# A change to a kernel

A Trainium2 kernel in Tile. Each change is traced through the code before it is run; then its result is given, and at the end why.

## The inputs

From the reference program:

~~~python
D_MODEL = 1024
BATCH = 1
SEQ = 256
DEPTH = 2
CHUNK = 64
HEAD_DIM = 64
N_HEADS_ATTN = 8
N_IDX_HEADS = 4
IDX_DIM = 64
TOPK_MAX = 256
Q_BLOCK = 64
N_HEADS_RET = 4
N_HEADS_MLSTM = 4
CONV_WIDTH = 4
ROPE_THETA = 10000.0
N_EXPERTS = 16
N_GROUPS = 4
EXPERTS_PER_GROUP = N_EXPERTS // N_GROUPS
TOP_K_EXPERTS = 2
D_FF_EXPERT = 256
LN_EPS = 1e-5
MIX_ATTN = N_HEADS_ATTN * HEAD_DIM
MIX_RET = N_HEADS_RET * HEAD_DIM
MIX_MLSTM = N_HEADS_MLSTM * HEAD_DIM
D_MIX = MIX_ATTN + MIX_RET + MIX_MLSTM
DEEPNORM_ALPHA = (2.0 * DEPTH) ** 0.25
DEEPNORM_BETA = (8.0 * DEPTH) ** -0.25
SPLIT_SIZES = (
    MIX_ATTN, MIX_ATTN, MIX_ATTN,
    N_IDX_HEADS * IDX_DIM, IDX_DIM, N_IDX_HEADS,
    MIX_RET, MIX_RET, MIX_RET, MIX_RET,
    MIX_MLSTM, MIX_MLSTM, MIX_MLSTM, MIX_MLSTM,
    N_HEADS_MLSTM, N_HEADS_MLSTM,
)
IN_PROJ_WIDTH = sum(SPLIT_SIZES)
SPLIT_OFFSETS = tuple(int(v) for v in np.cumsum((0,) + SPLIT_SIZES)[:-1])
SPLIT_POINTS = SPLIT_OFFSETS[1:]
~~~

The reference program's inputs, by name, type and shape:

~~~text
x: float32 [1, 256, 1024]
c: float32 [1, 1024]
positions: int32 [1, 256]
w_ada: float32 [2, 1024, 6144]
b_ada: float32 [2, 6144]
w_in: float32 [2, 1024, 3916]
i_bias: float32 [2, 4]
f_bias: float32 [2, 4]
conv_w: float32 [2, 4, 512]
conv_b: float32 [2, 512]
w_out: float32 [2, 1024, 1024]
ln_mix_g: float32 [2, 1024]
ln_mix_b: float32 [2, 1024]
w_router: float32 [1024, 16]
b_router: float32 [16]
w_gate: float32 [2, 16, 1024, 256]
w_up: float32 [2, 16, 1024, 256]
w_down: float32 [2, 16, 256, 1024]
ln_ffn_g: float32 [2, 1024]
ln_ffn_b: float32 [2, 1024]
~~~

## The kernel

This version passes the check below. Parts that the changes do not touch are left out, as marked.

~~~python
import math
from contextlib import ExitStack, nullcontext
import numpy as np
import concourse.bass as bass
import concourse.tile as tile
from concourse import mybir
from concourse.bass import ds
F32 = mybir.dt.float32
F32R = mybir.dt.float32r
BF = mybir.dt.bfloat16
I32 = mybir.dt.int32
U32 = mybir.dt.uint32
AF = mybir.ActivationFunctionType
OP = mybir.AluOpType
AX = mybir.AxisListType
P = 128
T = 256
D = 1024
KD = D // P
L = 2
E = 16
CAP = 64
EPS = 1e-5
ALPHA = (2.0 * L) ** 0.25
NEG = -1e30
HIDDEN = -3.0e38
TAKEN = -3.3e38
BEST = 3.0e38
WIDX = 332
WIN = (WIDX,) + (512,) * 7
AHEAD = 22
AHEAD_SPLIT = 400
NORM_FIRST = 4
DIRECT = 6
AHEADP = ((3, 5), (3, 5))
SP = ((3,), (3,))
DNS = ((7,), ())
LATE_ROWS = (False, True)
LATER = [{2: [(0, 5)], 6: [(0, 9), (1, 0), (1, 2)], 3: [(0, 6), (0, 7)], 5: [(0, 8)], 7: [(1, 3), (1, 1)], 1: [(0, 4)]}, {2: [(1, 5), (1, 8)], 6: [(1, 10), (1, 7), (1, 6)], 7: [(1, 9)]}]
EARLY = [[], [(1, 4)]]
LAST = [[(0, 10), (0, 11)], [(1, 11)]]
POOLED = [(1, 5), (0, 6), (0, 7)]
SLOT = {"ring": 1024, "X": 2048, "H": 2048, "O": 2048, "S": 2048, "P": 1024,
        "w": 512, "rope": 512, "sg": 512, "e": 512, "a": 512, "h": 256, "g0": 1024, "g1": 1024, "row": 1024}
BUFS = {"ring": 9, "X": 1, "H": 3, "O": 2, "S": 3, "P": 6,
        "w": 8, "rope": 4, "sg": 3, "e": 3, "a": 3, "h": 3, "g0": 1, "g1": 1, "row": 2}
BANKS = {"mm": 4, "s": 2, "t": 2}
PAR = {}
# ... lines 49 to 54 left out
NPAR = _n
W_OUT_ORDER = (6, 7, 4, 5, 0, 1, 2, 3)
class Stream:
    def __init__(self, nc, make, ahead):
        self.nc, self.make, self.ahead = nc, make, ahead
        self.src, self.index, self.tiles, self.at, self.stop = [], {}, {}, 0, None
    def add(self, key, ap, parts=4, tag="ring", which=None):
        n = ap.shape[-1] // parts
        for i in which or range(parts):
            self.index[key + (i,)] = len(self.src)
            self.src.append((key + (i,), ap[:, i * n:(i + 1) * n], tag))
    def advance(self, n):
        while self.at < min(n, len(self.src)):
            key, ap, tag = self.src[self.at]
            t = self.make(tag)
            w = ap.shape[-1]
            self.last = self.nc.sync.dma_start(t[:, :w], ap)
            self.tiles[key] = t
            self.at += 1
    def tile(self, key, k):
        if k == 0:
            self.two = self.get(key)
        return self.two
    def get(self, key):
        i = self.index[key]
        self.advance(min(i + 1 + self.ahead, self.stop or len(self.src)))
        return self.tiles.pop(key)
def trunk(tc, x_tok, x_chn, par, pos, rows, b_ada, w_ada, w_idx, w_in, w_out, w_gu, w_dn, out):
    with ExitStack() as ctx:
        _trunk(ctx, tc, x_tok, x_chn, par, pos, rows, b_ada, w_ada, w_idx, w_in, w_out, w_gu, w_dn, out)
def _trunk(ctx, tc, x_tok, x_chn, par, pos, rows, b_ada, w_ada, w_idx, w_in, w_out, w_gu, w_dn, out):
    nc = tc.nc
    V, A, G, PE = nc.vector, nc.scalar, nc.gpsimd, nc.tensor
    cst = ctx.enter_context(tc.tile_pool(name="cst", bufs=1))
    wk = ctx.enter_context(tc.tile_pool(name="wk", bufs=1))
    pools = {k: ctx.enter_context(tc.tile_pool(name="sb_" + k, bufs=n)) for k, n in BUFS.items()}
    banks = {k: ctx.enter_context(tc.tile_pool(name="ps_" + k, bufs=n, space=bass.MemoryType.PSUM)) for k, n in BANKS.items()}
    dram = ctx.enter_context(tc.tile_pool(name="dram", bufs=1, space=bass.MemoryType.DRAM))
    table = [dram.tile([DIRECT * P + 1, D], F32, name=f"table{l}") for l in range(L)]
    def ps(tag):
        return banks[tag].tile([P, 512], F32, name="ps_" + tag, tag=tag)
    def sb(tag, dt=F32):
        return pools[tag].tile([P, SLOT[tag]], dt, name="sb_" + tag, tag=tag)
    st = Stream(nc, sb, AHEAD)
    def chunk(l, n):
        return w_idx[l] if n == 0 else w_in[l, n - 1]
    def norm_rows(i):
        for j in range(2):
            st.add(("row", i, j), rows[2 * i + j, None, :].to_broadcast([P, D]), 1, "row")
    for l in range(L):
        if l == 0:
            st.add(("ada", l, 0), w_ada[l, 0])
            for i in range(4):
                if i < 3:
                    st.add(("ada", l, i + 1), w_ada[l, i + 1])
                for n in (0, 1):
                    st.add(("in", l, n), chunk(l, n), which=(i,))
        for la, na in EARLY[l]:
            st.add(("ada", la, na), w_ada[la, na])
        for n in range(8):
            if l or n > 1:
                st.add(("in", l, n), chunk(l, n))
            for la, na in LATER[l].get(n, ()):
                st.add(("ada", la, na), w_ada[la, na])
        norm_rows(2 * l)
        for n, which in ((0, (0, 1)), (1, (0, 1)), (0, (2,)), (1, (2,)), (0, (3,)), (1, (3,))):
            st.add(("out", l, n), w_out[l, n], which=which)
        for la, na in LAST[l]:
            st.add(("ada", la, na), w_ada[la, na])
        st.add(("gu", l, 0), w_gu[l, 0], 8, which=range(6))
        st.add(("dn", l, 0), w_dn[l, 0], 4, "P")
        st.add(("gu2", l, 1), w_gu[l, 1], 4, "S", range(2))
        st.add(("gu", l, 1), w_gu[l, 1], 8, which=(4, 5, 6))
        st.add(("dn", l, 1), w_dn[l, 1], 4, "P", (0, 1))
        st.add(("gu", l, 1), w_gu[l, 1], 8, "g0", which=(7,))
        st.add(("gu4", l, 0), w_gu[l, 0], 16, "w", range(12, 16))
        st.add(("gu2", l, 2), w_gu[l, 2], 4, "O", (0,))
        st.add(("gu", l, 2), w_gu[l, 2], 8, which=range(2, 6))
        st.add(("dn", l, 1), w_dn[l, 1], 4, "P", (2, 3))
        st.add(("gu", l, 2), w_gu[l, 2], 8, which=(6, 7))
        for p in range(2, E // 2):
            if p in SP[l]:
                st.add(("gu", l, p), w_gu[l, p], 8, which=range(2))
                st.add(("gu2", l, p), w_gu[l, p], 4, "S", (2,))
                st.add(("gu", l, p), w_gu[l, p], 8, which=(2, 3, 6, 7))
            elif p > 2:
                st.add(("gu", l, p), w_gu[l, p], 8)
            if p in DNS[l]:
                st.add(("dn", l, p), w_dn[l, p], 4, "P", (0, 1))
                st.add(("dn2", l, p), w_dn[l, p], 2, "S", (1,))
            else:
                st.add(("dn", l, p), w_dn[l, p], 4, "P")
            if p == 4:
                norm_rows(2 * l + 1)
    posi = cst.tile([P, 2], I32, name="posi")
    A.dma_start(posi, pos)
    pr = cst.tile([P, NPAR], F32, name="pr")
    nc.sync.dma_start(pr, par)
    xT = sb("H")
    st.advance(4)
    for i in range(4):
        nc.sync.dma_start(xT[:, i * 512:(i + 1) * 512], x_chn[:, i * 512:(i + 1) * 512])
        st.advance((8, 10, 12, 14)[i])
    def par_(k):
        return pr[:, PAR[k]]
    def act(o, i, f, bias=0.0, scale=1.0, accum=None):
        if accum is None:
            return A.activation(o, i, f, bias=bias, scale=scale)
        return A.activation(o, i, f, bias=bias, scale=scale, accum_out=accum)
    cact = cst.tile([P, KD], F32, name="cact")
    ce = cst.tile([P, 8], F32, name="ce")
# ... lines 166 to 170 left out
    rowz = cst.tile([P, 6, 256], F32, name="rowz")
# ... lines 172 to 176 left out
    bada = cst.tile([P, L, 8, 4], F32, name="bada")
    V.tensor_copy(bada, par_("bada").rearrange("p (l n j) -> p l n j", l=L, n=8))
    V.tensor_scalar(bada[:, :, :, 2:4], bada[:, :, :, 2:4], 1.0, None, op0=OP.add)
    ident = cst.tile([P, P], F32, name="ident")
# ... lines 181 to 183 left out
    ones = cst.tile([P, 1], F32, name="ones")
    V.memset(ones, 1.0)
    identb = cst.tile([P, P], BF, name="identb")
    V.tensor_copy(identb, ident)
    onesb = cst.tile([P, P], BF, name="onesb")
    V.memset(onesb, 1.0)
    blk = cst.tile([P, P], F32, name="blk")
# ... lines 191 to 193 left out
    cen = cst.tile([P, P], F32, name="cen")
    V.tensor_sub(cen, ident, blk)
    epsc = cst.tile([P, 1], F32, name="epsc")
    V.memset(epsc, EPS)
    unit = cst.tile([P, 2], F32, name="unit")
# ... lines 199 to 201 left out
    trin = cst.tile([P, P], BF, name="trin")
# ... lines 203 to 206 left out
    below = cst.tile([P, P], BF, name="below")
# ... lines 208 to 210 left out
    vis0 = cst.tile([P, 128], F32, name="vis0")
    V.memset(vis0, 0.0)
    V.memset(vis0[0:64, 64:128], HIDDEN)
    vis1 = cst.tile([P, 256], F32, name="vis1")
# ... lines 215 to 217 left out
    quad = cst.tile([P, 1], F32, name="quad")
    V.tensor_reduce(quad, ident.rearrange("p (g r) -> p g r", g=4)[:, :, 0], axis=AX.X, op=OP.add)
    sel16 = cst.tile([P, E], F32, name="sel16")
    V.tensor_reduce(sel16, ident.rearrange("p (g e) -> p e g", g=4)[:, 0:E, :], axis=AX.X, op=OP.add)
    iota64 = cst.tile([P, CAP], F32, name="iota64")
    G.iota(iota64, pattern=[[1, CAP]], base=1, channel_multiplier=0, allow_small_or_imprecise_dtypes=True)
    row0 = cst.tile([P, 2 * DIRECT], F32, name="row0")
    G.iota(row0, pattern=[[CAP, 2 * DIRECT]], base=0, channel_multiplier=0, allow_small_or_imprecise_dtypes=True)
    pidx = cst.tile([P, 1], F32, name="pidx")
    G.iota(pidx, pattern=[[0, 1]], base=1, channel_multiplier=1, allow_small_or_imprecise_dtypes=True)
    V.tensor_scalar(pidx[64:128, :], pidx[64:128, :], -64.0, None, op0=OP.add)
    hm = cst.tile([P, 4], F32, name="hm")
# ... lines 230 to 234 left out
    ropec = cst.tile([P, 2, 32], F32, name="ropec")
    ropes = cst.tile([P, 2, 32], F32, name="ropes")
    posf = cst.tile([P, 2], F32, name="posf")
    ang = sb("rope")[:, 0:64].rearrange("p (t f) -> p t f", t=2)
    kk = sb("rope")[:, 0:64].rearrange("p (t f) -> p t f", t=2)
# ... lines 240 to 243 left out
    MAGIC = 12582912.0
# ... lines 245 to 251 left out
    PI = 3.1415925
# ... lines 253 to 258 left out
    dec = cst.tile([P, 4, 256], F32, name="dec")
    rel = sb("e")[:, 0:256]
    G.iota(rel, pattern=[[1, 256]], base=0, channel_multiplier=-1, allow_small_or_imprecise_dtypes=True)
    lg8 = cst.tile([P, 1], F32, name="lg8")
# ... lines 263 to 269 left out
    identr = cst.tile([P, P], F32R, name="identr")
    V.tensor_copy(identr, ident)
    rankz = cst.tile([P, 256], BF, name="rankz")
# ... lines 273 to 279 left out
    modc = [cst.tile([P, 4, 8], F32, name=f"modc{l}") for l in range(L)]
    g1 = [[None, None] for _ in range(L)]
    def brow_of(l, n):
        half, kind = divmod(n, 6)
        r, c = divmod(4 * l + 2 * half + kind - 4, 3)
        return 32 * r + 32, brow[:, c, :]
    def ada_half(pa, l, n, i, bias=False):
        w = [st.get(("ada", l, n, i + j)) for j in range(2)]
        for g in range(4):
            k = 2 * i + g
            PE.matmul(pa[32 * g:32 * g + 32, :], cact[:, k:k + 1].to_broadcast([P, 32]), w[g // 2][:, (g % 2) * 512:(g % 2) * 512 + 512],
                      start=(i == 0), stop=(i == 2), tile_position=(0, 32 * g))
        if bias and i == 0:
            r, b = brow_of(l, n)
            PE.matmul(pa[0:32, :], ident[:, r:r + 1].to_broadcast([P, 32]), b, start=False, stop=False, tile_position=(0, 0))
    def ada_sums(l, n, tag, bias=False):
        pa = ps(tag)
        for i in (0, 2):
            ada_half(pa, l, n, i, bias)
        return pa
    def ada(l, n, tag="t"):
        a = sb("a")
        (V.tensor_copy if n < 4 and l == 0 else A.copy)(a, ada_sums(l, n, tag))
        modulation(l, n, a, quad, tag)
    pending = []
    def ada_pool(l, n):
        a = sb("a")
        for i in range(4):
            w = st.get(("ada", l, n, i))
            for j in range(2):
                k = 2 * i + j
                q = w[:, j * 512:(j + 1) * 512]
                o = a if k == 0 else q
                act(o, q, AF.Copy, scale=cact[:, k:k + 1])
                if k:
                    G.tensor_tensor(a, a, q, op=OP.add)
        return a
    def modulation(l, n, a, sel, tag, biased=False, after=None):
        half, kind = divmod(n, 6)
        pb = ps(tag)
        if kind > 3:
            kind -= 4
            if kind == 0:
                g1[l][half] = sb(f"g{half}")
            o = slice(kind * 512, kind * 512 + 512)
            if not biased:
                r, b = brow_of(l, n)
                V.tensor_tensor(a[r:r + 1, :], a[r:r + 1, :], b[r:r + 1, :], op=OP.add)
            with tc.issue_after(after.ins) if after else nullcontext():
                PE.matmul(pb, sel.to_broadcast([P, P]), a, start=True, stop=True)
            if half:
                act(g1[l][half][:, o], pb, AF.Identity, bias=unit[:, 0:1], scale=1.0 / ALPHA)
            else:
                act(g1[l][half][:, o], pb, AF.Identity, bias=ones)
        else:
            if sel is quad:
                for j in range(4):
                    PE.transpose(pb[:, j * P:(j + 1) * P], a[:, j * P:(j + 1) * P], ident)
                m = wk.tile([P, 4], F32, name="mod", tag="mod", bufs=2)
                V.tensor_reduce(m, pb.rearrange("p (j g r) -> p j g r", j=4, g=4)[:, :, :, 0], axis=AX.X, op=OP.add)
            else:
                m = pb[:, 0:4]
                for j in range(4):
                    PE.matmul(pb[:, j:j + 1], a[:, j * P:(j + 1) * P], sel, start=True, stop=True)
            V.tensor_tensor(modc[l][:, 2 * half:2 * half + 2, 2 * kind:2 * kind + 2], m.rearrange("p (s k) -> p s k", s=2),
                            bada[:, l, 4 * half + kind, :].rearrange("p (s k) -> p s k", s=2), op=OP.add)
    def split(hi, lo, src):
        A.copy(hi, src)
        V.tensor_tensor(lo, src, hi.bitcast(F32), op=OP.subtract)
    def wsplit(src, after=None):
        n = src.shape[-1]
        hi, lo = sb("w", F32R)[:, :n], sb("w", F32R)[:, :n]
        if after is not None:
            with tc.issue_after(normeda[min(after, 1)].ins):
                A.copy(hi, src)
            with tc.issue_after(normed.ins if after else lstat.last.ins):
                V.tensor_tensor(lo, src, hi.bitcast(F32), op=OP.subtract)
            return hi, lo
        with tc.high_priority(offset=AHEAD_SPLIT):
            split(hi, lo, src)
        return hi, lo
    def three(o, a, b, start, stop):
        PE.matmul(o, a[0], b[0], start=start, stop=False)
        PE.matmul(o, a[1], b[0], start=False, stop=False)
        return PE.matmul(o, a[0], b[1], start=False, stop=stop)
    def lstat(parts, eps=epsc):
        bs = wk.tile([P, 2, 6], F32, name="bs", tag="bs", bufs=2)
        for i, q in enumerate(parts):
            V.bn_stats(bs[:, i, :], q)
        mv = wk.tile([P, 2], F32, name="mv", tag="mv", bufs=2)
        lstat.last = V.bn_aggr(mv, bs)
        rs = wk.tile([P, 1], F32, name="rs", tag="rs", bufs=2)
        act(rs, mv[:, 1:2], AF.Ln, bias=eps)
        act(rs, rs, AF.Exp, scale=-0.5)
        return mv, rs
    def shift(m, rs):
        mr = wk.tile([P, 1], F32, name="mr", tag="mr", bufs=2)
        G.tensor_scalar(mr, m[:, 0:1], rs, -1.0, op0=OP.mult, op1=OP.mult)
        return mr
    def affine_rows(dst, xn, i, add=False):
        t = [st.get(("row", i, j, 0)) for j in range(2)]
        for c0 in (0, 512):
            for tt in range(2):
                o = slice(tt * D + c0, tt * D + c0 + 512)
                q = (xn if add else dst)[:, o]
                G.tensor_tensor(q, xn[:, o], t[0][:, c0:c0 + 512], op=OP.mult)
                G.tensor_tensor(q, q, t[1][:, c0:c0 + 512], op=OP.add)
                if add:
                    G.tensor_tensor(dst[:, o], dst[:, o], q, op=OP.add)
    def projections(l, hT, inputs=None):
        hv = [t.rearrange("p (k t) -> p k t", k=KD) for t in hT]
        def blocks(n, q=range(4)):
            for i in q:
                w = st.get(("in", l, n, i))
                for k in range(2):
                    yield 2 * i + k, w[:, k * WIN[n]:(k + 1) * WIN[n]]
        def rows_part(k, w, tiles, shared=False):
            for tt in range(2):
                three(tiles[tt], [h[:, k, tt * P:(tt + 1) * P] for h in hv], w, k == 0 and not (shared and tt),
                      k == KD - 1 and not (shared and tt == 0))
        def cols_part(k, w, tiles):
            for j, t in enumerate(tiles):
                three(t, [x[:, j * P:(j + 1) * P] for x in w], [h[:, k, :] for h in hv], k == 0 and j % 2 == 0,
                      k == KD - 1 and j % 2 == 1)
        def rows_proj(n, tiles):
            for k, w in blocks(n):
                rows_part(k, wsplit(w, k if n == 0 and k < NORM_FIRST else None), tiles)
            behind(n)
        def mixed_proj(n, rows, cols):
            for k, w in blocks(n):
                w = wsplit(w)
                rows_part(k, [x[:, 0:256] for x in w], rows, True)
                cols_part(k, [x[:, 256:512] for x in w], cols)
            behind(n)
        def behind(n):
            if l == 0 and n == 5:
                with tc.issue_after(st.last.ins):
                    nc.sync.dma_start(xres, x_tok)
            while pending:
                modulation(*pending.pop(0), ones, "t")
            for la, na in LATER[l].get(n, ()):
                if (la, na) in POOLED:
                    pending.append((la, na, ada_pool(la, na)))
                else:
                    ada(la, na)
        def rope(src, dst, nh, tt):
            cb = ropec[:, tt, None, :].to_broadcast([P, 2 * nh, 32])
            sn = ropes[:, tt, None, :].to_broadcast([P, 2 * nh, 32])
            r1, r2 = sb("rope"), sb("rope")
# ... lines 429 to 437 left out
        oT = [sb("O", F32R), sb("O", F32R)]
# ... lines 439 to 453 left out
        iwm = wk.tile([P, 2, 12], F32, name="iwm", tag="iwm")
        kq = sb("S")
# ... lines 456 to 460 left out
            iq = sb("rope")
# ... lines 462 to 470 left out
        for tt in range(2):
            n = P * (tt + 1)
            sc = wk.tile([P, n], F32, name=f"sc{tt}", tag=f"sc{tt}")
            rl = sb("P")[:, :4 * n].rearrange("p (h s) -> p h s", h=4)
# ... lines 475 to 483 left out
            m8 = wk.tile([P, 8], F32, name=f"m8{tt}", tag=f"m8{tt}")
# ... lines 485 to 490 left out
        aqT = sb("S")[:, 0:1024].rearrange("p (j t) -> p j t", j=4)
# ... lines 492 to 497 left out
                q = sb("rope")
# ... lines 499 to 504 left out
        pTs = [[sb("P")[:, 0:768].rearrange("p (h t) -> p h t", h=2) for _ in range(2)] for _ in range(2)]
        for tt in range(2):
            n = P * (tt + 1)
            per = 512 // n
            mx = wk.tile([P, 8], F32, name="mx", tag="mx", bufs=2)
            sm = wk.tile([P, 8], F32, name="sm", tag="sm", bufs=2)
# ... lines 511 to 517 left out
                    sg = sb("sg")
# ... lines 519 to 544 left out
        fx, fa, fs = (sb("rope")[0:4, 0:256] for _ in range(3))
# ... lines 546 to 561 left out
        acol = wk.tile([P, 2, 4], F32, name="acol", tag="acol")
        V.tensor_scalar(acol, pc[:, 0:256].rearrange("p (t h) -> p t h", t=2)[:, :, 0:4], lg8, None, op0=OP.add)
        wT = [sb("P")[:, 0:768].rearrange("p (h t) -> p h t", h=2) for _ in range(2)]
        wT = [wT[h // 2][:, h % 2, :] for h in range(4)]
        em = sb("sg")
# ... lines 567 to 584 left out
        cvs = sb("H").rearrange("p (i j t) -> p i j t", i=2, j=4)
        cv, sg = cvs[:, 0], cvs[:, 1]
        mq = sb("S")
# ... lines 588 to 591 left out
            def tap(i):
                o = PAR["conv_w"].start + l * 16 + j * 4 + i
                return pr[:, o:o + 1]
# ... lines 595 to 599 left out
        act(sg, cv, AF.Exp, scale=-1.0)
        act(sg, sg, AF.Ln, bias=ones)
        act(sg, sg, AF.Exp, scale=-1.0)
        V.tensor_tensor(mqk, sg, cv, op=OP.mult)
        def scores(q, k):
            for j in range(2):
                pq = [ps("s") for _ in range(2)]
                for k0, q0, o in ((0, 0, slice(0, 256)), (128, 128, slice(256, 384))):
                    for s, r in enumerate((slice(0, 64), slice(64, 128))):
                        PE.matmul(pq[s][:, o], k[r, j, k0:k0 + 128], q[r, j, q0:256], start=True, stop=True, tile_position=(64 * s, 0))
                for s in range(2):
                    yield 2 * j + s, pq[s]
# ... lines 612 to 622 left out
        def causal_out(o, lhs, rhs):
            for j in range(2):
                for c0, c1, r0, kt, a, b in ((0, 128, 0, 0, True, True), (128, 256, 128, 0, True, False), (128, 256, 256, 1, False, True)):
                    for s in range(2):
                        PE.matmul(o[s * 64:s * 64 + 64, j * 256 + c0:j * 256 + c1], lhs(kt, 2 * j + s),
                                  rhs[2 * j + s][:, r0:r0 + 128], start=a, stop=b, tile_position=(0, 64 * s))
# ... lines 629 to 640 left out
        PE.matmul(pcn, cen, em, start=True, stop=True)
        def head_rstd(src):
            sq = sb("e")
            act(sq, src, AF.Square)
            pvv = ps("s")
            PE.matmul(pvv, blk, sq, start=True, stop=True)
            act(sq, pvv, AF.Ln, bias=epsc)
            act(sq, sq, AF.Exp, scale=-0.5)
            return sq
        def out_split(o0, nb, src):
            hi, lo = (o[:, o0:o0 + nb, :] for o in ov)
            s3 = src.rearrange("p (k t) -> p k t", k=nb)
            A.copy(hi, s3)
            V.tensor_tensor(lo, s3, hi.bitcast(F32), op=OP.subtract)
# ... lines 655 to 659 left out
        rq = sb("S")
        rqk = rq[:, 0:1024].rearrange("p (h t) -> p h t", h=4)
        for tt in range(2):
            q = sb("rope")
# ... lines 664 to 668 left out
        sdb = sb("S")
# ... lines 670 to 678 left out
        for tt in range(2):
            v3 = pv[tt].rearrange("p (h d) -> p h d", h=4)
            mu = wk.tile([P, 4], F32, name="mu", tag="mu", bufs=2)
# ... lines 682 to 689 left out
        py = ps("s")
        causal_out(py, lambda kt, h: rv[:, kt, h * 64:(h + 1) * 64], sd)
        rstd = head_rstd(py)
        V.tensor_tensor(rstd, py, rstd, op=OP.mult)
# ... lines 694 to 697 left out
        av = sb("S")[:, 0:1024].rearrange("p (t d) -> p t d", t=2)
# ... lines 699 to 710 left out
    def residual(z, x, p, tt, n):
        o = slice(tt * D + n * 512, tt * D + n * 512 + 512)
        V.scalar_tensor_tensor(z[:, o], x[:, o], ALPHA, p[tt][n], op0=OP.mult, op1=OP.add)
        return z[:, o]
    def make_aff(gcol, bcol, sc, sh, name):
        gp = wk.tile([P, 8], F32, name=name + "g", tag=name + "g")
        bp = wk.tile([P, 8], F32, name=name + "b", tag=name + "b")
        V.tensor_tensor(gp, gcol, sc, op=OP.mult)
        V.tensor_tensor(bp, bcol, sc, op=OP.mult)
        V.tensor_tensor(bp, bp, sh, op=OP.add)
        return gp, bp
    def transposed(xn, tt, k):
        pt = ps("t")
        for j in range(4):
            PE.transpose(pt[:, j * P:(j + 1) * P], xn[:, tt * D + (k + j) * P:tt * D + (k + j + 1) * P], ident)
        return pt
    xn = None
    for l in range(L):
        sh, sc = modc[l][:, 0, :], modc[l][:, 1, :]
        hT = [sb("H", F32R), sb("H", F32R)]
        def inputs(i):
            ada(0, i)
            for k in (2 * i, 2 * i + 1):
                h = sb("h")
                V.tensor_scalar(h, xT[:, k * 256:(k + 1) * 256], sc[:, k:k + 1], sh[:, k:k + 1], op0=OP.mult, op1=OP.add)
                split(hT[0][:, k * 256:(k + 1) * 256], hT[1][:, k * 256:(k + 1) * 256], h)
        if l == 0:
            xres = sb("X")
        else:
# ... lines 740 to 759 left out
            for la, na in EARLY[l]:
                a = sb("a")
                with tc.issue_after(moved.ins):
                    A.copy(a, sums)
                modulation(la, na, a, quad, "t", True)
            xres = sb("X")
            affine_rows(xres, xn, 2 * l - 1)
        oT = projections(l, hT, inputs)
        while pending:
            modulation(*pending.pop(0), ones, "t")
        st.stop = st.index[("gu4", l, 0, 15)] + 1
        ov = [t.rearrange("p (k t) -> p k t", k=KD) for t in oT]
        pd = [[None, None], [None, None]]
        xn = z = sb("H")
        def out_part(tt, n, j, w):
            return three(pd[tt][n], [o[:, W_OUT_ORDER[j], tt * P:(tt + 1) * P] for o in ov], w, j == 0, j == KD - 1)
        def out_w(n, j):
            if j % 2 == 0:
                out_w.w = st.get(("out", l, n, j // 2))
                for i in range(2):
                    q = out_w.w[:, i * 512:(i + 1) * 512]
                    with tc.high_priority(offset=AHEAD_SPLIT):
                        G.tensor_tensor(q, q, g1[l][0][:, n * 512:(n + 1) * 512], op=OP.mult)
            return wsplit(out_w.w[:, (j % 2) * 512:(j % 2) * 512 + 512])
        for ns, js in (((0,), (0, 1, 2, 3)), ((1,), (0, 1, 2, 3)), ((0, 1), (4, 5))):
            for n in ns:
# ... lines 786 to 788 left out
                for j in js:
                    w = out_w(n, j)
                    for tt in range(2):
                        out_part(tt, n, j, w)
        ws = [(n, j, out_w(n, j)) for n in range(2) for j in (6, 7)]
        gp, bp = make_aff(par_("lnm_g")[:, l * 8:l * 8 + 8], par_("lnm_b")[:, l * 8:l * 8 + 8], modc[l][:, 3, :], modc[l][:, 2, :], "afff")
        wrg = wk.tile([P, KD, E], F32, name="wrg", tag="wrg")
        V.tensor_tensor(wrg, wr, gp[:, :, None].to_broadcast([P, KD, E]), op=OP.mult)
        pl = ps("s")
        for k in range(KD):
            PE.matmul(pl[:, 0:2 * E], bp[:, k:k + 1].to_broadcast([P, P]), wr[:, k, None, :].to_broadcast([P, 2, E]), start=(k == 0), stop=False)
        xh, xl = sb("H", F32R), sb("H", F32R)
        h2 = sb("O")
        h2v = h2.rearrange("p (t k x) -> p t k x", t=2, k=KD)
        last = None
        for tt in range(2):
            for n, j, w in ws:
# ... lines 806 to 827 left out
        sg = wk.tile([P, 2, E], F32, name="sig", tag="sig")
# ... lines 829 to 833 left out
        V.tensor_scalar(sg, sg, 1.0, None, op0=OP.add)
        V.reciprocal(sg, sg)
        bi = wk.tile([P, 2, E], F32, name="bi", tag="bi")
        V.tensor_tensor(bi, sg, par_("br")[:, None, :].to_broadcast([P, 2, E]), op=OP.add)
        b4 = bi.rearrange("p t (g x) -> p (t g) x", x=4)
        s6 = wk.tile([P, 8, 6], F32, name="s6", tag="s6")
# ... lines 840 to 843 left out
        gs = wk.tile([P, 2, 8], F32, name="gs", tag="gs")
        V.memset(gs, HIDDEN)
        V.tensor_reduce(gs[:, :, 0:4], s6.rearrange("p (t g) x -> p t g x", t=2), axis=AX.X, op=OP.max)
        top = wk.tile([P, 2, 8], F32, name="top", tag="top")
        V.memset(top, 3.0e38)
        cand = wk.tile([P, 2, E], F32, name="cand", tag="cand")
        sel = wk.tile([P, 2, E], F32, name="sel", tag="sel")
# ... lines 851 to 861 left out
        selb = wk.tile([P, 2, E], BF, name="selb", tag="selb")
        V.tensor_scalar(selb, cand, TAKEN, None, op0=OP.is_equal)
        V.tensor_scalar(sel, cand, TAKEN, None, op0=OP.is_equal)
        gate = wk.tile([P, 2, E], F32, name="gate", tag="gate")
        gsum = wk.tile([P, 2], F32, name="gsum", tag="gsum")
# ... lines 867 to 872 left out
        rank = wk.tile([P, 2, E], F32, name="rank", tag="rank")
        V.scalar_tensor_tensor(rank, pk[:, 0:2 * E].rearrange("p (t e) -> p t e", t=2), 1.0, sel, op0=OP.add, op1=OP.mult)
        most = wk.tile([P, 1], F32, name="most", tag="most")
        mosti = wk.tile([P, 1], I32, name="mosti", tag="mosti")
        V.tensor_reduce(most, pk[:, 2 * E:3 * E], axis=AX.X, op=OP.max)
        V.tensor_copy(mosti, most)
        oh = sb("O", F32R)
        ohv = oh.rearrange("p (t e s) -> p t e s", t=2, e=E)
        def one_hot(qs):
            for tt in range(2):
                for q in qs:
                    last = V.tensor_tensor(ohv[:, tt, 4 * q:4 * q + 4, :], iota64[:, None, :].to_broadcast([P, 4, CAP]),
                                    rank[:, tt, 4 * q:4 * q + 4, None].to_broadcast([P, 4, CAP]), op=OP.is_equal)
            return last
        one_hot((0,))
        V.tensor_tensor(gate, sg, sel, op=OP.mult)
        V.tensor_reduce(gsum, gate, axis=AX.X, op=OP.add)
        V.reciprocal(gsum, gsum)
        V.tensor_tensor(gate, gate, gsum[:, :, None].to_broadcast([P, 2, E]), op=OP.mult)
        count = nc.values_load(mosti[0:1, 0:1], min_val=0, max_val=T)
        xrow = sb("X")
        G.memset(xrow, 0.0)
        def overflow():
            fg = wk.tile([P, 2, E], F32, name="fg", tag="fg")
            V.tensor_scalar(fg, rank, float(CAP), None, op0=OP.is_gt)
            V.tensor_tensor(fg, fg, gate, op=OP.mult)
            fa = [[sb("a"), sb("a")], [sb("a"), sb("e")]]
            wt = [sb("w") for _ in range(4)]
            for k in range(KD):
                V.tensor_scalar(h2v[:, :, k, :], h2v[:, :, k, :], gp[:, k:k + 1], bp[:, k:k + 1], op0=OP.mult, op1=OP.add)
            for tt in range(2):
                for n in range(2):
                    V.memset(fa[tt][n], 0.0)
            with tc.For_i(0, E // 2, 1) as ip:
                for s in range(2):
                    pt = [ps("mm") for _ in range(2)]
                    for kh in range(2):
                        for k in range(4):
                            nc.sync.dma_start(wt[k], w_gu[l, ds(ip, 1), :, kh * 4096:(kh + 1) * 4096].rearrange("a p (q s k n) -> s q k (a p) n", q=2, s=2, k=2)[s, k // 2, k % 2])
                        for tt in range(2):
                            for k in range(4):
                                PE.matmul(pt[tt], h2v[:, tt, 4 * kh + k, :], wt[k],
                                          start=(kh == 0 and k == 0), stop=(kh == 1 and k == 3))
                    for k in range(4):
                        nc.sync.dma_start(wt[k], w_dn[l, ds(ip, 1)].rearrange("a p (n s k c) -> s n k (a p) c", n=2, s=2, k=2)[s, k // 2, k % 2])
                    for tt in range(2):
                        si = sb("rope")[:, 0:256]
                        act(si, pt[tt][:, 0:256], AF.Exp, scale=-1.0)
                        act(si, si, AF.Ln, bias=ones)
                        act(si, si, AF.Exp, scale=-1.0)
                        V.scalar_tensor_tensor(si, pt[tt][:, 0:256], fg[:, tt, s:s + 1], si, op0=OP.mult, op1=OP.mult)
                        V.tensor_tensor(si, pt[tt][:, 256:512], si, op=OP.mult)
                        ph = ps("t")
                        for j in range(2):
                            PE.transpose(ph[:, j * P:(j + 1) * P], si[:, j * P:(j + 1) * P], ident)
                        hd = sb("sg")[:, 0:256]
                        A.copy(hd, ph[:, 0:256])
                        for n in range(2):
                            po = ps("t")
                            for k in range(2):
                                PE.matmul(po, hd[:, k * P:(k + 1) * P], wt[2 * n + k],
                                          start=(k == 0), stop=(k == 1))
                            V.tensor_tensor(fa[tt][n], po, fa[tt][n], op=OP.add)
                nx = sb("e")[:, 0:2 * E].rearrange("p (t e) -> p t e", t=2)
                V.tensor_copy(nx, fg)
                V.tensor_copy(fg[:, :, 0:E - 2], nx[:, :, 2:E])
            for tt in range(2):
                for n in range(2):
                    o = slice(tt * D + n * 512, tt * D + (n + 1) * 512)
                    V.tensor_tensor(fa[tt][n], fa[tt][n], g1[l][1][:, n * 512:(n + 1) * 512], op=OP.mult)
                    V.tensor_tensor(xrow[:, o], fa[tt][n], xrow[:, o], op=OP.add)
        def gather(xg, q, k0):
# ... lines 945 to 951 left out
            for j in range(2):
# ... lines 953 to 956 left out
                else:
                    V.tensor_scalar(o, t, gp[:, k:k + 1], bp[:, k:k + 1], op0=OP.mult, op1=OP.add)
            return last
        xg = sb("S")
        gl = gather(xg, 0, 0)
        for (la, na), q in zip(LAST[l], pa):
            with tc.issue_after(ae.ins):
                a = sb("a")
                A.copy(a, q)
            modulation(la, na, a, quad, "mm", True, gl if na == 11 else None)
        with tc.If(count > CAP):
            overflow()
        st.stop = None
        hot = one_hot((1, 2, 3))
        prk = ps("t")
        for tt in range(2):
            PE.transpose(prk[0:E, tt * P:(tt + 1) * P], rank[:, tt, :], ident)
        V.tensor_copy(rankz[0:E, :], prk[0:E, 0:256])
        gx = wk.tile([P, 2, 8, 4], F32R, name="gx", tag="gx")
# ... lines 976 to 978 left out
        at = wk.tile([P, 2, 2 * DIRECT], F32, name="at", tag="at")
        has = wk.tile([P, 2, 2 * DIRECT], F32, name="has", tag="has")
        two = wk.tile([P, 2, 8], F32, name="two", tag="two")
        which = wk.tile([P, 2, 2], U32, name="which", tag="which")
# ... lines 983 to 989 left out
        def table_rows():
            for i in range(2):
                r = sb("H")
                for tt in range(2):
                    o = slice(tt * D, (tt + 1) * D)
                    G.indirect_dma_start(out=r[:, o], out_offset=None, in_=table[l],
                                         in_offset=bass.IndirectOffsetOnAxis(ap=which[:, tt, i:i + 1], axis=0),
                                         bounds_check=DIRECT * P, oob_is_err=False)
                    for c0 in (0, 512):
                        o = slice(tt * D + c0, tt * D + c0 + 512)
                        V.tensor_tensor(xrow[:, o], xrow[:, o], r[:, o], op=OP.add)
        def slot_gates():
            pgs = ps("t")
            for p in range(E // 2):
                for tt in range(2):
                    PE.matmul(pgs[:, 4 * p:4 * p + 4], oh[:, tt * D + p * P:tt * D + (p + 1) * P], gx[:, tt, p, :], start=(tt == 0), stop=(tt == 1))
            sgt = wk.tile([P, 8, 4], F32, name="sgt", tag="sgt")
            sgate = wk.tile([P, 8], F32, name="sgate", tag="sgate")
            V.tensor_tensor(sgt, pgs[:, 0:32].rearrange("p (x c) -> p x c", c=4), hm[:, None, :].to_broadcast([P, 8, 4]), op=OP.mult)
            V.tensor_reduce(sgate, sgt, axis=AX.X, op=OP.add)
            return sgate
        for p in range(E // 2):
            if l == L - 1 and p == 5:
                ends = [st.get(("row", 2 * L - 1, j, 0)) for j in range(2)]
            pgu = ps("s")
            if p and p % 2 == 0 and p - 1 not in AHEADP[l]:
                xg = sb("S")
            elif p % 2 == 0 and p:
                xg = xnext
            if p in AHEADP[l]:
                xnext = sb("S")
            order = (2, 3, 0, 1) if p == 1 else range(4)
            for i in order:
                if p == 0 and i or p and p % 2 == 0 and p - 1 not in AHEADP[l]:
                    gather(xg, p // 2, 2 * i)
                if p in AHEADP[l]:
                    gather(xnext, p // 2 + 1, 2 * i)
                if ("gu2", l, p, i) in st.index:
                    w = st.get(("gu2", l, p, i))
                    ws = [w[:, 0:1024], w[:, 1024:2048]]
                    ws = [[w[:, k * 512:(k + 1) * 512] for k in range(2)] for w in ws]
                elif p == 0 and i == 3:
                    ws = [[st.get(("gu4", l, p, 12 + 2 * s + k)) for k in range(2)] for s in range(2)]
                else:
                    ws = [st.get(("gu", l, p, 2 * i + s)) for s in range(2)]
                    ws = [[w[:, k * 512:(k + 1) * 512] for k in range(2)] for w in ws]
                for k in range(2):
                    for s in range(2):
                        c0 = (2 * i + k) * 256 + p % 2 * P + s * 64
                        PE.matmul(pgu[s * 64:s * 64 + 64, :], xg[:, c0:c0 + 64], ws[s][k],
                                  start=(i == order[0] and k == 0), stop=(i == order[3] and k == 1), tile_position=(0, 64 * s))
            if p == 0:
                sgate = slot_gates()
            if p == 1:
                with tc.issue_after(stored.ins):
                    affine_rows(xrow, xn, 2 * l, True)
            if p == DIRECT:
                py = [[ps("mm") for _ in range(2)] for _ in range(2)]
                table_rows()
            def slot_rows(pt):
                for s in range(2):
                    PE.matmul(pt[s * 64:s * 64 + 64, 256:512], identb[:, 2 * p + s:2 * p + s + 1].to_broadcast([P, 64]), rankz,
                              start=True, stop=True, tile_position=(0, 64 * s))
                ohT = sb("e", F32R)[:, 0:256]
                V.tensor_scalar(ohT, pt[:, 256:512], pidx, None, op0=OP.is_equal)
                return ohT
# ... lines 1056 to 1062 left out
            si = sb("rope")[:, 0:256]
# ... lines 1064 to 1068 left out
            for j in range(2):
                PE.transpose(pt[:, j * P:(j + 1) * P], si[:, j * P:(j + 1) * P], ident)
            hdT = sb("sg")[:, 0:256].rearrange("p (j t) -> p j t", j=2)
            A.copy(hdT, pt[:, 0:256].rearrange("p (j t) -> p j t", j=2))
            if late and p >= DIRECT:
                ohT = slot_rows(pt)
            for n in range(2):
                if ("dn2", l, p, n) in st.index:
                    wd = st.get(("dn2", l, p, n))
                    wd = [wd[:, 0:1024], wd[:, 1024:2048]]
                else:
                    wd = [st.get(("dn", l, p, 2 * n + s)) for s in range(2)]
                wd = [w.rearrange("p (k n) -> p k n", k=2) for w in wd]
                pyb = ps("t" if p >= DIRECT else "mm")
                for k in range(2):
                    for s in range(2):
                        PE.matmul(pyb[s * 64:s * 64 + 64, :], hdT[:, k, s * 64:s * 64 + 64], wd[s][:, k, :],
                                  start=(k == 0), stop=(k == 1), tile_position=(0, 64 * s))
                yg = sb("e")
                if p < DIRECT:
                    V.tensor_tensor(yg, pyb, g1[l][1][:, n * 512:(n + 1) * 512], op=OP.mult)
                    stored = G.dma_start(table[l][1 + p * P:1 + (p + 1) * P, n * 512:(n + 1) * 512], yg)
                    continue
                if p == E // 2 - 1 and n == 1:
                    parts = (yg,)
                else:
                    parts = sb("w", F32R), sb("w", F32R)
                with tc.high_priority(offset=AHEAD_SPLIT):
                    V.tensor_tensor(yg, pyb, g1[l][1][:, n * 512:(n + 1) * 512], op=OP.mult)
# ... lines 1098 to 1106 left out
                for tt in range(2):
                    for m, y in enumerate(parts):
                        o = ohT[:, tt * P:(tt + 1) * P]
                        tail = PE.matmul(py[tt][n], o if len(parts) == 2 else o.bitcast(F32), y, start=(p == DIRECT and m == 0), stop=(p == E // 2 - 1 and m == len(parts) - 1))
        xn = z = sb("H")
        if l < L - 1:
# ... lines 1113 to 1116 left out
                normed = V.tensor_scalar(xn[:, o], py[tt][0], m[:, 0:1], rs, op0=OP.subtract, op1=OP.mult)
                o = slice(tt * D + 512, tt * D + D)
                normeda = normeda[1:] + [act(xn[:, o], py[tt][1], AF.Identity, scale=rs, bias=shift(m, rs))]
    for tt in range(2):
        m, rs = lstat(py[tt], unit[:, 1:2])
        mr = shift(m, rs)
        for n in range(2):
            o = slice(tt * D + n * 512, tt * D + (n + 1) * 512)
            c = slice(n * 512, (n + 1) * 512)
            if n == 0:
                e = G if tt == 0 else V
                act(z[:, o], py[tt][n], AF.Identity, scale=rs, bias=mr)
                e.tensor_tensor(z[:, o], z[:, o], ends[0][:, c], op=OP.mult)
                e.tensor_tensor(z[:, o], z[:, o], ends[1][:, c], op=OP.add)
            else:
# ... lines 1132 to 1141 left out
    def cols(v, n):
        return v.reshape(-1, n, P).transpose(2, 0, 1).reshape(P, -1)
# ... lines 1144 to 1154 left out
    rows = []
# ... lines 1156 to 1173 left out
    gu = np.concatenate([a["w_gate"], a["w_up"]], -1)
# ... lines 1175 to 1177 left out
def kernel(**inputs):
    import concourse.bacc as _bacc
    from concourse.bass_utils import run_bass_kernel_spmd as _run
    nc = _bacc.Bacc("TRN2", target_bir_lowering=False, num_devices=1, dynamic_dma_scratch_size=1024)
    arrays = layout(**inputs)
    args = {k: nc.dram_tensor(k, v.shape, mybir.dt.from_np(v.dtype), kind="ExternalInput").ap() for k, v in arrays.items()}
    args["out"] = nc.dram_tensor("out", (P, 2 * D), F32, kind="ExternalOutput").ap()
    with tile.TileContext(nc, schedule_with_timeline_sim=True) as tc:
        trunk(tc, **args)
    r = _run(nc, [arrays], core_ids=[0])
    return np.ascontiguousarray(r.results[0]["out"].reshape(P, 2, D).transpose(1, 0, 2).reshape(1, T, D))
~~~

## The check

Each version is built for the chip and then run in the instruction-level simulator with its race detector on. The run must end, and the outputs must be finite and agree with the reference within bounds. A version can fail by a data race, a semaphore race, a deadlock, NaN or inf, wrong values, a read of memory that it has not written, or a refusal by the build. The simulator fills memory that was never written with NaN and refuses most reads of bytes that still belong to an earlier tile. Tile gives a tile its slot at its first write; tiles of one tag take their slots in the order in which the code first writes them, while other ready work may be reordered; a deadlock over slots is found when the kernel is built.

## Change 1, to the kernel above

~~~diff
--- before.py
+++ after.py
@@ -42,7 +42,7 @@
 POOLED = [(1, 5), (0, 6), (0, 7)]
 SLOT = {"ring": 1024, "X": 2048, "H": 2048, "O": 2048, "S": 2048, "P": 1024,
         "w": 512, "rope": 512, "sg": 512, "e": 512, "a": 512, "h": 256, "g0": 1024, "g1": 1024, "row": 1024}
-BUFS = {"ring": 9, "X": 1, "H": 3, "O": 2, "S": 3, "P": 6,
+BUFS = {"ring": 10, "X": 1, "H": 3, "O": 2, "S": 3, "P": 6,
         "w": 8, "rope": 4, "sg": 3, "e": 3, "a": 3, "h": 3, "g0": 1, "g1": 1, "row": 2}
 BANKS = {"mm": 4, "s": 2, "t": 2}
 PAR = {}
@@ -114,6 +114,8 @@
         for n in range(8):
             if l or n > 1:
                 st.add(("in", l, n), chunk(l, n))
+            if l and n == 0:
+                norm_rows(2 * l - 1)
             for la, na in LATER[l].get(n, ()):
                 st.add(("ada", la, na), w_ada[la, na])
         norm_rows(2 * l)
@@ -124,14 +126,14 @@
         st.add(("gu", l, 0), w_gu[l, 0], 8, which=range(6))
         st.add(("dn", l, 0), w_dn[l, 0], 4, "P")
         st.add(("gu2", l, 1), w_gu[l, 1], 4, "S", range(2))
-        st.add(("gu", l, 1), w_gu[l, 1], 8, which=(4, 5, 6))
+        st.add(("gu", l, 1), w_gu[l, 1], 8, which=(4, 5, 6, 7))
         st.add(("dn", l, 1), w_dn[l, 1], 4, "P", (0, 1))
-        st.add(("gu", l, 1), w_gu[l, 1], 8, "g0", which=(7,))
+        st.add(("dn", l, 1), w_dn[l, 1], 4, "g0", (2,))
         st.add(("gu4", l, 0), w_gu[l, 0], 16, "w", range(12, 16))
+        st.add(("dn4", l, 1), w_dn[l, 1], 8, "w", (6, 7))
+        st.add(("gu4", l, 2), w_gu[l, 2], 16, "w", (14, 15))
         st.add(("gu2", l, 2), w_gu[l, 2], 4, "O", (0,))
-        st.add(("gu", l, 2), w_gu[l, 2], 8, which=range(2, 6))
-        st.add(("dn", l, 1), w_dn[l, 1], 4, "P", (2, 3))
-        st.add(("gu", l, 2), w_gu[l, 2], 8, which=(6, 7))
+        st.add(("gu", l, 2), w_gu[l, 2], 8, which=range(2, 7))
         for p in range(2, E // 2):
             if p in SP[l]:
                 st.add(("gu", l, p), w_gu[l, p], 8, which=range(2))
@@ -144,8 +146,7 @@
                 st.add(("dn2", l, p), w_dn[l, p], 2, "S", (1,))
             else:
                 st.add(("dn", l, p), w_dn[l, p], 4, "P")
-            if p == 4:
-                norm_rows(2 * l + 1)
+    norm_rows(2 * L - 1)
     posi = cst.tile([P, 2], I32, name="posi")
     A.dma_start(posi, pos)
     pr = cst.tile([P, NPAR], F32, name="pr")
@@ -767,7 +768,8 @@
         oT = projections(l, hT, inputs)
         while pending:
             modulation(*pending.pop(0), ones, "t")
-        st.stop = st.index[("gu4", l, 0, 15)] + 1
+        st.stop = st.index[("gu4", l, 2, 15)] + 1
+        st.ahead = AHEAD + 6
         ov = [t.rearrange("p (k t) -> p k t", k=KD) for t in oT]
         pd = [[None, None], [None, None]]
         xn = z = sb("H")
@@ -897,7 +899,7 @@
             V.tensor_scalar(fg, rank, float(CAP), None, op0=OP.is_gt)
             V.tensor_tensor(fg, fg, gate, op=OP.mult)
             fa = [[sb("a"), sb("a")], [sb("a"), sb("e")]]
-            wt = [sb("w") for _ in range(4)]
+            wt = [sb("rope") for _ in range(4)]
             for k in range(KD):
                 V.tensor_scalar(h2v[:, :, k, :], h2v[:, :, k, :], gp[:, k:k + 1], bp[:, k:k + 1], op0=OP.mult, op1=OP.add)
             for tt in range(2):
@@ -916,7 +918,7 @@
                     for k in range(4):
                         nc.sync.dma_start(wt[k], w_dn[l, ds(ip, 1)].rearrange("a p (n s k c) -> s n k (a p) c", n=2, s=2, k=2)[s, k // 2, k % 2])
                     for tt in range(2):
-                        si = sb("rope")[:, 0:256]
+                        si = sb("h")
                         act(si, pt[tt][:, 0:256], AF.Exp, scale=-1.0)
                         act(si, si, AF.Ln, bias=ones)
                         act(si, si, AF.Exp, scale=-1.0)
@@ -925,7 +927,7 @@
                         ph = ps("t")
                         for j in range(2):
                             PE.transpose(ph[:, j * P:(j + 1) * P], si[:, j * P:(j + 1) * P], ident)
-                        hd = sb("sg")[:, 0:256]
+                        hd = sb("h")
                         A.copy(hd, ph[:, 0:256])
                         for n in range(2):
                             po = ps("t")
@@ -966,7 +968,7 @@
             modulation(la, na, a, quad, "mm", True, gl if na == 11 else None)
         with tc.If(count > CAP):
             overflow()
-        st.stop = None
+        st.stop, st.ahead = None, AHEAD
         hot = one_hot((1, 2, 3))
         prk = ps("t")
         for tt in range(2):
@@ -1008,9 +1010,13 @@
             V.tensor_tensor(sgt, pgs[:, 0:32].rearrange("p (x c) -> p x c", c=4), hm[:, None, :].to_broadcast([P, 8, 4]), op=OP.mult)
             V.tensor_reduce(sgate, sgt, axis=AX.X, op=OP.add)
             return sgate
+        def parts_of(key):
+            fine = (key[0] + "4",) + key[1:3]
+            if fine + (2 * key[3],) in st.index:
+                return [st.get(fine + (2 * key[3] + k,)) for k in range(2)]
+            w = st.get(key)
+            return [w[:, k * 512:(k + 1) * 512] for k in range(2)]
         for p in range(E // 2):
-            if l == L - 1 and p == 5:
-                ends = [st.get(("row", 2 * L - 1, j, 0)) for j in range(2)]
             pgu = ps("s")
             if p and p % 2 == 0 and p - 1 not in AHEADP[l]:
                 xg = sb("S")
@@ -1028,11 +1034,8 @@
                     w = st.get(("gu2", l, p, i))
                     ws = [w[:, 0:1024], w[:, 1024:2048]]
                     ws = [[w[:, k * 512:(k + 1) * 512] for k in range(2)] for w in ws]
-                elif p == 0 and i == 3:
-                    ws = [[st.get(("gu4", l, p, 12 + 2 * s + k)) for k in range(2)] for s in range(2)]
                 else:
-                    ws = [st.get(("gu", l, p, 2 * i + s)) for s in range(2)]
-                    ws = [[w[:, k * 512:(k + 1) * 512] for k in range(2)] for w in ws]
+                    ws = [parts_of(("gu", l, p, 2 * i + s)) for s in range(2)]
                 for k in range(2):
                     for s in range(2):
                         c0 = (2 * i + k) * 256 + p % 2 * P + s * 64
@@ -1076,13 +1079,13 @@
                 if ("dn2", l, p, n) in st.index:
                     wd = st.get(("dn2", l, p, n))
                     wd = [wd[:, 0:1024], wd[:, 1024:2048]]
+                    wd = [[w[:, k * 512:(k + 1) * 512] for k in range(2)] for w in wd]
                 else:
-                    wd = [st.get(("dn", l, p, 2 * n + s)) for s in range(2)]
-                wd = [w.rearrange("p (k n) -> p k n", k=2) for w in wd]
+                    wd = [parts_of(("dn", l, p, 2 * n + s)) for s in range(2)]
                 pyb = ps("t" if p >= DIRECT else "mm")
                 for k in range(2):
                     for s in range(2):
-                        PE.matmul(pyb[s * 64:s * 64 + 64, :], hdT[:, k, s * 64:s * 64 + 64], wd[s][:, k, :],
+                        PE.matmul(pyb[s * 64:s * 64 + 64, :], hdT[:, k, s * 64:s * 64 + 64], wd[s][k],
                                   start=(k == 0), stop=(k == 1), tile_position=(0, 64 * s))
                 yg = sb("e")
                 if p < DIRECT:
@@ -1117,6 +1120,7 @@
                 normed = V.tensor_scalar(xn[:, o], py[tt][0], m[:, 0:1], rs, op0=OP.subtract, op1=OP.mult)
                 o = slice(tt * D + 512, tt * D + D)
                 normeda = normeda[1:] + [act(xn[:, o], py[tt][1], AF.Identity, scale=rs, bias=shift(m, rs))]
+    ends = [st.get(("row", 2 * L - 1, j, 0)) for j in range(2)]
     for tt in range(2):
         m, rs = lstat(py[tt], unit[:, 1:2])
         mr = shift(m, rs)
~~~

### Trace

1. The diff, hunk by hunk.
 - `BUFS["ring"]` goes from 9 to 10 slots of 4 KiB.
 - Row stream: the pair for `affine_rows(xres, xn, 1)` moves behind `("in",1,0)`, and the final pair moves to the end of the stream.
 - Prefetch order: gu part 7 of p=1 goes to ring, dn part 2 of p=1 to `g0`, dn part 3 to two `w` tiles, and gu part 7 of p=2 to two `w` tiles.
 - `st.stop` moves to `("gu4",l,2,15)` and `st.ahead` becomes 28. Both are reset after the `If`.
 - `overflow`: `wt` moves from tag `w` to `rope`; `si` and `hd` move to `h`.
 - `parts_of` replaces the weight lookups, and down weights become lists of halves.
 - `ends` is fetched after both layers.

2. Space. The pools in KiB: ring 40, X 8, H 24, O 16, S 24, P 24, w 16, rope 8, sg 6, e 6, a 6, h 3, g0 4, g1 4, row 8, which is 197. Printed constants include `rowz` 6 and `dec` 4, about 17 with the small ones. The `wk` tiles come to about 5, and `pr` depends on the omitted `NPAR`. The Trainium skill (SBUF) gives 224 KiB active per partition, and the kernel asks for a 1024-byte scratch. The estimate is near 220 KiB, but omitted allocations prevent an exact byte total. No overrun is shown.

3. Do the new keys name the right bytes? `w_dn` in 8 parts has 4096/8 = 512 columns each, so parts 6 and 7 are the two halves of part 3. `parts_of(("dn",l,1,3))` looks up `("dn4",l,1,6)` and fetches 6 and 7. `w_gu` in 16 parts gives 512 columns, so 14 and 15 are part 7 of p=2. For p=0, parts 6 and 7 map to 12, 13 and 14, 15.

4. Is each part present once? p=1 has gu2 0,1 (parts 0 to 3) and ring 4 to 7; its dn has P 0,1, g0 2 and w 6,7. p=2 has gu2 0 (parts 0,1), ring 2 to 6 and w 14,15. The `gu2` test comes first, so parts 0,1 are not fetched twice. `wd[s][k]` is `[P, 512]`, the same columns as the old rearranged view.

5. Rows. In layer 1, `affine_rows(xres, xn, 1)` runs before the projections. Its get forces the DMAs through the four `("in",1,0)` tiles, and these fit in 10 ring slots without being consumed. The two row slots were last held by row pair 0, read at p=1 of layer 0. Pair 2 follows pair 1, and pair 3 follows pair 2, read at p=1 of layer 1. `ends` gets pair 3 before its first read. No key is popped twice.

6. `g0`, one slot. `g1[l][0]` is last read in `out_w`; the dn tile follows and is read at p=1. `g1[1][0]` is created only in layer 1. Those `out_w` multiplies do not need the dn tile, so no cycle forms.

7. Ring at the stop: gu p=0 holds 6 and gu p=1 holds 4, exactly 10. P holds dn 4 + 2 = 6 of 6. S holds two gu2 tiles plus `xg`, 3 of 3.

8. `w`, 8 slots, during `out_w`. Count layer 0 from its row pair: rows 0-1, out 2-9, ada 10-17, gu 18-23, dn 24-27, gu2 28-29, gu 30-33, dn 34-35, g0 36, w 37-44, stop 45. The get of out tile 9 advances to 9+1+28 = 38, so w tile 37 precedes the last four `wsplit` tiles. Layer 1 has one ada fewer: w is 33-40, and stop is 41. Gets 5, 6, 7, 8 and 9 emit 33, 34, 35, 36 and 37. Previously the get of tile 9 in layer 1 reached 32, just short of any `w` tile.

9. Does that deadlock? `ws` holds eight `w` tiles, all read for tt=0 and again for tt=1. In layer 1 four slots hold stream tiles until p=0, and four hold hi/lo of (0,6) and (0,7). Tile 37 then needs a release. The tt=1 products of (0,6) and (0,7) write `pd[1][0]`, and their operands are ready without any n=1 tile. The scheduler may move ready work forward, so those products can release four slots. These go to 37, hi/lo of (1,6) and hi of (1,7). Then (1,6) can finish for both tt, freeing a slot for lo of (1,7).

10. Step 9 depends on the tt=1 products not being tied behind all tt=0 products. The loop body is left out, including any use of `last`. A forced chain would make a cycle; the printed lines show none. In layer 0 the same argument covers the single tile 37.

11. At the `If`: the last ada get reaches 17+29 = 46 in layer 0 and 13+29 = 42 in layer 1, both past the stop. Eight stream tiles then fill `w`. A `w` request in `overflow` would hang, but `wt` is now `rope`, taking its 4 slots. `si` and `hd` use `h`, 256 wide and 3 slots, and each is released within its trip. No other `rope` tile is requested inside `overflow`. After the `If`, p=0 frees four `w` tiles, p=1 two and p=2 two, before the `parts` tiles of p=6.

12. S later, layer 0: p=3 holds `xg`, `xnext` and gu2(3,2), 3 of 3. p=5 holds `xg`, `xnext` and perhaps dn2(7), also 3. The O tile for p=2 waits for `h2` as before.

13. Matmul operands keep legal shapes, banks and tile positions. The accumulation flags are unchanged: k=0 starts and k=1 stops in each 64-partition half.

14. Weighing: keys, values and row order are consistent. The first risk is a slot deadlock in `w` around `ws`, possible only with ordering in omitted lines; space comes second. The riskiest new access is the early DMA into `w`. The printed line closing it is `for n, j, w in ws:` under `for tt in range(2):`, whose tt=1, n=0 products are independent of n=1. The forecast is a pass, with deadlock as the main alternative.

Verdict before the run: it passes the check (chance of passing: 63 in 100).

### Result

The version deadlocked.

~~~text
DeadlockException: Deadlock detected!
Tile gs_5575 (needed by I-5576, InstMemset from kernel.py::847) is waiting for a slot of tag 'gs' (without tag= or offset=, a tile's tag is its name) of pool 'wk' (bufs=1); all of that tag's slots are held by gs_2459.
Tile top_5578 (needed by I-5579, InstMemset from kernel.py::850) is waiting for a slot of tag 'top' (without tag= or offset=, a tile's tag is its name) of pool 'wk' (bufs=1); all of that tag's slots are held by top_2462.
Tile sb_row_3420 (needed by I-3421, InstDMACopy from kernel.py::71) is waiting for a slot of tag 'row' of pool 'sb_row' (bufs=2); all of that tag's slots are held by sb_row_1834, sb_row_1836.
Tile sb_X_2514 (needed by I-2515, InstMemset from kernel.py::896) is waiting for a slot of tag 'X' of pool 'sb_X' (bufs=1); all of that tag's slots are held by sb_X_278.
Tile sb_P_2803 (needed by I-2804, InstDMACopy from kernel.py::71) is waiting for a slot of tag 'P' of pool 'sb_P' (bufs=6); all of that tag's slots are held by sb_P_2125, sb_P_2127, sb_P_2129, sb_P_2131, sb_P_2235, sb_P_2259.
Tile sb_ring_2062 (needed by I-2063, InstDMACopy from kernel.py::71) is waiting for a slot of tag 'ring' of pool 'sb_ring' (bufs=10); all of that tag's slots are held by sb_ring_1890, sb_ring_1943, sb_ring_1965, sb_ring_1987, sb_ring_2009, sb_ring_2033, sb_ring_2035, sb_ring_2041, sb_ring_2043, sb_ring_2060.
Tile sb_w_2304 (needed by I-2306, InstTensorTensor from kernel.py::349) is waiting for a slot of tag 'w' of pool 'sb_w' (bufs=8); all of that tag's slots are held by sb_w_2287, sb_w_2288, sb_w_2291, sb_w_2292, sb_w_2295, sb_w_2299, sb_w_2300, sb_w_2303.
If the tiles on a line above must be live at the same time, raise bufs= for their tag or give some of them another tag.
  line 1189, in kernel: with tile.TileContext(nc, schedule_with_timeline_sim=True) as tc:
~~~

## Trying a fix

The deciding `w` line is in layer 0: lo tile 2304 of (1,7) has no slot. The holders are hi/lo of (0,6) and (0,7) (2287, 2288, 2291, 2292), stream tile 37 (2295), hi/lo of (1,6) (2299, 2300) and hi 2303. Step 8's count puts tile 37 there: `st.ahead = AHEAD + 6` makes the get of out tile 9 advance to 38. A left-out line likely ties the tt=1 products behind tt=0, the case step 10 leaves open. Then (0,6) cannot be released before (1,7) exists, so all eight `ws` tiles must live together. The ring line follows, since 1890 fits out tile 9. Layer 1 repeats it from 33. One repair is to keep `w` stream tiles behind `ws`. Capping `stop` does this and keeps the deeper prefetch.

~~~diff
--- before.py
+++ after.py
@@ -769,5 +769,5 @@
         while pending:
             modulation(*pending.pop(0), ones, "t")
-        st.stop = st.index[("gu4", l, 2, 15)] + 1
+        st.stop = st.index[("gu4", l, 0, 12)]
         st.ahead = AHEAD + 6
         ov = [t.rearrange("p (k t) -> p k t", k=KD) for t in oT]
@@ -794,4 +794,5 @@
                         out_part(tt, n, j, w)
         ws = [(n, j, out_w(n, j)) for n in range(2) for j in (6, 7)]
+        st.stop = st.index[("gu4", l, 2, 15)] + 1
         gp, bp = make_aff(par_("lnm_g")[:, l * 8:l * 8 + 8], par_("lnm_b")[:, l * 8:l * 8 + 8], modc[l][:, 3, :], modc[l][:, 2, :], "afff")
         wrg = wk.tile([P, KD, E], F32, name="wrg", tag="wrg")
~~~

The out gets now stop at 37 in layer 0 and 33 in layer 1, so `ws` alone takes the eight `w` slots and its products need no later tile. The stop then moves to 45 and 41, which the ada gets still reach before the `If`, provided those left-out gets follow `ws`. Tile counts and space do not change. Remaining risks are the moved rows and the overflow tags, neither tested by a completed build; a pass is more likely than not. Chance of passing: 77 in 100.

The patched version passed the check.

The run confirms that keeping `w` stream tiles behind `ws` ends the deadlock. The patch cures the fault for the check, and the patched version was not run on a chip. It gives up issuing tile 37 in layer 0, and 33 to 37 in layer 1, during the out gets; the rest of the lookahead stays. The order of the tt=1 products and the place of the ada gets are guesses at left-out lines.

## Why change 1 failed

A slot of a tag returns only after the last use of the tile that holds it, so the tiles live together in a region must fit in `bufs`. Tile's slot rule, as the check states it, the counts of the code and a left-out line that likely ties the tt=1 products behind tt=0 decide the case. Before the change the same eight `w` tiles of `ws` filled the tag. The lookahead of 22 protected them: the get of out tile 9 then stopped before index 9+1+22 = 32, and in the old order the first `w` stream tile had index 36 in layer 0 and 32 in layer 1.

On a chip. The build stops while the instructions are being ordered, so no program exists and nothing reaches a chip.

The trace in hindsight. Step 8 found the right tile, and its arithmetic for layer 0 was right. Step 9 went wrong: it let "The scheduler may move ready work forward" stand as proof that the tt=1 products of (0,6) and (0,7) would free slots. That reordering is allowed only if no line ties the tt=1 products behind tt=0, and a left-out line likely does. Step 10 saw the danger, then set the doubt aside with "the printed lines show none"; its last sentence, that the same argument covers tile 37 in layer 0, is the case that the build refused. Step 14 named the loop itself as the line that closes it.

`for tt in range(2):` encloses `for n, j, w in ws:`, so each pair's last use lies in the second pass, after all four pairs have been used once. If a left-out line holds the products to that order, as is likely, that leaves no margin in the tag for even one stream tile: nothing frees a slot. The message reports no wait for `w` in layer 1, where step 8 counts five such tiles, because the ordering had already stopped at the `ws` tiles of layer 0; the patched version keeps those five behind `ws` as well.

To carry over. When a change raises a prefetch distance or redirects stream tiles to a shared tag, and the reads that would free slots are tied in code order, add, for each tag, the tiles that are prefetched inside a code region ahead of a tile of that tag that the region still needs, and read only after it, to the tiles that the region keeps live, and compare with `bufs`. Do not count on a reordering to free a slot where a line may tie that work behind the tile that waits.
